# A change to a kernel

A Trainium2 kernel in raw Bass. Each change is traced through the code before it is run; then its result is given, and at the end why.

## The inputs

From the reference program:

~~~python
D_MODEL = 1024
BATCH = 1
SEQ = 256
DEPTH = 1
PLE_DIM = 256
EPS = 1e-6
GLA_HEADS = 4
GLA_DK = 128
GLA_DV = 256
GLA_QK_W = GLA_HEADS * GLA_DK
GLA_V_W = GLA_HEADS * GLA_DV
GLA_RANK = 16
GLA_TAU = 16.0
GLA_CHUNK = 64
ATT_GROUPS = ((128, 1), (512, 4), (2048, 16))
ATT_HEADS_PER_GROUP = 4
ATT_HEAD_DIM = 64
ATT_HEADS = ATT_HEADS_PER_GROUP * len(ATT_GROUPS)
ATT_W = ATT_HEADS * ATT_HEAD_DIM
ATT_OUT_W = ATT_HEADS_PER_GROUP * ATT_HEAD_DIM
ROT_DIM = ATT_HEAD_DIM // 4
ROPE_THETA = 500000.0
N_EXPERTS = 32
TOP_K = 4
D_EXPERT = D_MODEL
SWIGLU_ALPHA = 1.702
SWIGLU_LIMIT = 7.0
IN_SPLITS = (GLA_QK_W, GLA_QK_W, GLA_V_W, GLA_V_W, 2 * GLA_RANK, ATT_W, ATT_W, ATT_W, D_MODEL, D_MODEL)
IN_COLS = sum(IN_SPLITS)
kernel_name = 'hybrid_gla_dilated_moe_encoder'
_drawn_inputs = setup_inputs
def setup_inputs(seed: int = 0) -> dict:
    key = jax.random.key(seed)
    ks = jax.random.split(key, 24)
    f32 = jnp.float32
    nrm = lambda kk, shape, scale: jax.random.normal(kk, shape, f32) * scale
    gain = lambda kk, shape: 1.0 + 0.02 * jax.random.normal(kk, shape, f32)
    return {
        'x': nrm(ks[0], (BATCH, SEQ, D_MODEL), 1.0),
        'p': nrm(ks[1], (DEPTH, BATCH, SEQ, PLE_DIM), 1.0),
        'positions': jnp.tile(jnp.arange(SEQ, dtype=jnp.int32)[None, :], (BATCH, 1)),
        'norm_mix': gain(ks[2], (DEPTH, D_MODEL)),
        'w_in': nrm(ks[3], (DEPTH, D_MODEL, IN_COLS), D_MODEL ** -0.5),
        'gla_fgate_up': nrm(ks[4], (DEPTH, 2, GLA_RANK, GLA_QK_W), GLA_RANK ** -0.5),
        'gla_fgate_bias': nrm(ks[5], (DEPTH, 2, GLA_QK_W), 0.1),
        'gla_out_norm': gain(ks[6], (DEPTH, GLA_HEADS, GLA_DV)),
        'w_branch_gla': nrm(ks[7], (DEPTH, GLA_V_W, D_MODEL), GLA_V_W ** -0.5),
        'w_branch_attn': nrm(ks[8], (DEPTH, ATT_OUT_W, D_MODEL), ATT_OUT_W ** -0.5),
        'w_out': nrm(ks[9], (DEPTH, D_MODEL, D_MODEL), D_MODEL ** -0.5),
        'norm_ffn': gain(ks[10], (DEPTH, D_MODEL)),
        'router_w': nrm(ks[11], (DEPTH, D_MODEL, N_EXPERTS), D_MODEL ** -0.5),
        'router_b': nrm(ks[12], (DEPTH, N_EXPERTS), 0.01),
        'expert_w1': nrm(ks[13], (DEPTH, N_EXPERTS, D_MODEL, 2 * D_EXPERT), D_MODEL ** -0.5),
        'expert_b1': nrm(ks[14], (DEPTH, N_EXPERTS, 2 * D_EXPERT), 0.01),
        'expert_w2': nrm(ks[15], (DEPTH, N_EXPERTS, D_EXPERT, D_MODEL), D_EXPERT ** -0.5),
        'expert_b2': nrm(ks[16], (DEPTH, N_EXPERTS, D_MODEL), 0.01),
        'norm_ple': gain(ks[17], (DEPTH, D_MODEL)),
        'ple_gate_w': nrm(ks[18], (DEPTH, D_MODEL, D_MODEL), D_MODEL ** -0.5),
        'ple_proj': nrm(ks[19], (DEPTH, PLE_DIM, D_MODEL), PLE_DIM ** -0.5),
        'norm_final': gain(ks[20], (D_MODEL,)),
    }
def setup_inputs(seed=0):
    import zlib
    import numpy as np
    out = dict(_drawn_inputs(seed))
    spreads = {}
    factors = {'gla_out_norm': 3.437,
     'expert_b1': 8.0,
     'expert_b2': 8.0,
     'norm_ple': 152.118,
     'norm_final': 25.695}
    for name, (base, spread) in spreads.items():
        noise = np.random.default_rng([zlib.crc32(name.encode()), seed]).standard_normal(out[name].shape)
        drawn = base * np.exp(spread * noise) if base else spread * noise
        out[name] = jnp.asarray(drawn.astype(out[name].dtype))
    for name, factor in factors.items():
        out[name] = (out[name] * factor).astype(out[name].dtype)
    return out
~~~

## The kernel

This version passes the check below. Parts that the changes do not touch are left out, as marked.

~~~python
from contextlib import ExitStack
import math
import numpy as np
import concourse.bass as bass
from concourse import mybir
F32 = mybir.dt.float32
BF16 = mybir.dt.bfloat16
I32 = mybir.dt.int32
U32 = mybir.dt.uint32
ALU = mybir.AluOpType
ACT = mybir.ActivationFunctionType
AX = mybir.AxisListType.X
P = 128
D = 1024
SEQ = 256
NT = SEQ // P
KC = D // P
EPS = 1e-6
BANK = 512
GH, DK, DV = 4, 128, 256
RANK = 16
TAU = 16.0
CH = 64
NCH = SEQ // CH
AH, HD, GROUPS = 4, 64, 3
# ... lines 26 to 32 left out
NE, TOPK = 32, 4
# ... lines 34 to 38 left out
C_Q, C_K = 0, GH * DK
C_V = C_K + GH * DK
C_R = C_V + GH * DV
C_LOW = C_R + GH * DV
# ... lines 43 to 46 left out
SLABS = [(C_LOW, 2 * RANK, True), (C_Q, 512, True), (C_K, 512, True), (C_V, 512, False), (C_V + 512, 512, False),
         (C_QA, 512, False), (C_QA + 512, 512, False), (C_QA + 1024, 512, False),
         (C_VA, 512, False), (C_VA + 512, AW - 512, False), (C_R, 512, False), (C_R + 512, 512, False),
         (C_GA, 512, True), (C_GA + 512, 512, True), (C_GB, 512, True), (C_GB + 512, 512, True)]
# ... lines 51 to 54 left out
def build(nc, x, p, positions, norm_mix, w_in, fgate_up, fgate_bias, out_norm, w_gla, w_att, w_out, norm_ffn,
          router_w, router_b, w1, b1, w2, b2, norm_ple, ple_gate_w, ple_proj, norm_final, out):
    with ExitStack() as ctx:
        def sb(name, shape, dt=F32):
            return ctx.enter_context(nc.sbuf_tensor(name, shape, dt))
        def sem(name):
            return ctx.enter_context(nc.semaphore(name))
        RING = sb("RING", [P, WSLOTS, 2048])
        ringf = RING[:, :, :].rearrange("p s n -> p (s n)")
        AREA = sb("AREA", [P, 96 * 256])
        def at(kib, n):
            return AREA[:, kib * 256:kib * 256 + n]
# ... lines 67 to 70 left out
        W_A = slot(0, KC * D).rearrange("p (k n) -> p k n", k=KC)
# ... lines 72 to 92 left out
        X = at(0, 2048).rearrange("p (t d) -> p t d", t=NT)
        H = at(8, 2048).rearrange("p (t d) -> p t d", t=NT)
        HT = at(16, 2048).rearrange("p (k s) -> p k s", k=KC)
        QK_T = at(24, 2048)
        YT = at(24, 2048).rearrange("p (k s) -> p k s", k=KC)
        V = at(32, 2048).rearrange("p (t d) -> p t d", t=NT)
        R = at(40, 2048).rearrange("p (t d) -> p t d", t=NT)
        GA = at(48, 2048).rearrange("p (k s) -> p k s", k=KC)
        GB = at(56, 2048).rearrange("p (k s) -> p k s", k=KC)
        QKA = at(64, 3072).rearrange("p (t f) -> p t f", t=NT)
        VA = at(76, 1536).rearrange("p (t f) -> p t f", t=NT)
        AM = at(82, 1536).bitcast(I32).rearrange("p (t j) -> p t j", t=NT)
        W_B = at(88, 2048).rearrange("p (k n) -> p k n", k=2)
# ... lines 106 to 124 stand in the diff
        TRI = sb("TRI", [P, P])
        MF = sb("MF", [P, CH])
        MB = sb("MB", [P, CH])
        IOS = sb("IOS", [P, CAP])
        IO32 = sb("IO32", [P, NE])
        UB = sb("UB", [NE, D])
        VEC = slot(6, P)[0:40, :]
        COL = sb("COL", [P, 40])
        RW = sb("RW", [P, KC, NE])
        RB = sb("RB", [1, NE])
# ... lines 135 to 137 left out
        SS = sb("SS", [P, 16])
        POSI = sb("POSI", [P, NT], I32)
# ... lines 140 to 145 left out
        MX = sb("MX", [P, 4 * 8])
        LOG = sb("LOG", [P, NT, NE])
        TOP = sb("TOP", [P, NT, 8])
        TOPI = sb("TOPI", [P, NT, 8], U32)
        TOPF = sb("TOPF", [P, NT, 8])
        TW = sb("TW", [P, NT, 8])
        GATES = sb("GATES", [P, NT, NE])
        SEL = sb("SEL", [P, NT, NE])
        RANKS = sb("RANKS", [P, NT, NE])
        GATT = sb("GATT", [NE, SEQ])
        CNT = sb("CNT", [P, 1])
# ... lines 157 to 160 left out
        PS = ctx.enter_context(nc.psum_tensor("PS", [P, 8, BANK], F32))
        def bank(i, n=BANK, base=0):
            return PS[:, i, base:base + n]
# ... lines 164 to 173 stand in the diff
        vec_turned, cols_ready = sem("vec_turned"), sem("cols_ready")
        slab_done, slab_act, slab_dve, sil = sem("slab_done"), sem("slab_emptied_act"), sem("slab_emptied_dve"), sem("r_sigmoid")
        z_done, z_read, z_abs, lse_part, g_cum = sem("z_done"), sem("z_read"), sem("z_abs"), sem("z_log"), sem("g_cum")
        diff, expd, expd_used = sem("gla_diff"), sem("gla_exp"), sem("gla_exp_used")
        qt_ready, kst_ready, scores_done, st_ready = sem("qt_ready"), sem("kst_ready"), sem("gla_scores"), sem("st_ready")
        kst_turned, kstok_ready, kv_done, state_ready = sem("kst_turned"), sem("kstok_ready"), sem("kv_done"), sem("state_ready")
        o_done, o_sq, y_ready = sem("o_done"), sem("o_squares"), sem("y_ready")
        ang_ready, trig, rotated = sem("ang_ready"), sem("trig_ready"), sem("rotated")
        qka_turned, qkat_ready = sem("qka_turned"), sem("qkat_ready")
        att_s, att_masked, att_max, att_exp, att_prob = (sem(n) for n in ("att_scores", "att_masked", "att_max", "att_exp", "att_prob"))
        att_t, pt_ready, att_o, yat_ready = sem("att_turned"), sem("pt_ready"), sem("att_out"), sem("yat_ready")
        a_done, a_used, b_done, m_ready = sem("branch_a_done"), sem("branch_a_used"), sem("branch_b_done"), sem("merged")
        mix_done, x_mixed = sem("mix_done"), sem("x_mixed")
        p_turned, ptt_ready, pp_done, pp_ready = sem("p_turned"), sem("ptt_ready"), sem("pp_done"), sem("pp_ready")
        log_done, log_read, logits_max, top_exp = sem("log_done"), sem("log_read"), sem("top_ready"), sem("top_exp")
        sel_ready, rank_done, gatt_done, gatt_ready, b2_done = (sem(n) for n in ("sel_ready", "rank_done", "gatt_done", "gatt_ready", "b2_done"))
        flag_ready, b1p_ready, b2_added = sem("flag_ready"), sem("b1p_ready"), sem("b2_added")
        land = [sem(f"w_land{s}") for s in range(WSLOTS)]
        w_used = sem("w_used")
        onehot, gd_ready, tg_done, gt_ready = sem("onehot_ready"), sem("gd_ready"), sem("gd_turned"), sem("gt_ready")
        ga_done, ht_ready, hid_done, gate_in = sem("gathered"), sem("hte_ready"), sem("hid_done"), sem("gate_ready")
# ... lines 195 to 201 stand in the diff
                count[s.name] = count.get(s.name, 0) + 1
                ins.then_inc(s, 1)
                eng.wait_ge(s, count[s.name])
# ... lines 205 to 214 left out
                    body(q)
            eng.nop()
# ... lines 217 to 257 stand in the diff
                        eng.dma_start(RING[:, s, :], w1[0, e, s * P:(s + 1) * P, :]).then_inc(land[s], 16)
                    else:
                        eng.dma_start(RING[:, s, :].rearrange("p (a n) -> p a n", a=2),
                                      w2[0, e, (s - 8) * 2 * P:(s - 7) * 2 * P, :].rearrange("(a p) n -> p a n", p=P)
                                      ).then_inc(land[s], 16)
# ... lines 263 to 269 stand in the diff
                with eng.Fori(first, NE) as e:
                    for s in range(WSLOTS):
                        n = q * NE + e
# ... lines 273 to 276 left out
                        else:
# ... lines 278 to 288 stand in the diff
            step(eng.memset(UB[:, :], 0.0), u_zero)
            step(eng.memset(IDENT[:, :], 0.0))
# ... lines 291 to 298 left out
            for h in range(2):
                rows = slice(CH * h, CH * h + CH)
                step(eng.affine_select(out=MF[rows, :], in_=MF[rows, :], compare_op=ALU.is_ge, fill=0.0, base=0,
                                       pattern=[[1, CH]], channel_multiplier=-1))
                step(eng.affine_select(out=MB[rows, :], in_=MB[rows, :], compare_op=ALU.is_gt, fill=0.0, base=0,
                                       pattern=[[-1, CH]], channel_multiplier=1))
            step(eng.iota(IOS[:, :], pattern=[[1, CAP]], base=0, channel_multiplier=0, allow_small_or_imprecise_dtypes=True))
# ... lines 306 to 322 stand in the diff
                eng.wait_ge(slab_done, i + 1)
# ... lines 324 to 328 left out
            eng.wait_ge(z_done, 1)
            for c in range(8):
                ins = act(G_B0[:, c * SEQ:(c + 1) * SEQ], bank(4 + c // 2, SEQ, c % 2 * SEQ), ACT.Identity,
                          bias=COL[:, 32 + c:33 + c])
# ... lines 333 to 364 left out
            for t in range(NT):
                for h in range(GH):
                    step(act(YJUNK[:, 0:DV], PS[:, 4 + 2 * t + h // 2, h % 2 * DV:h % 2 * DV + DV], ACT.Square,
                             accum_out=SS[:, 4 + GH * t + h:5 + GH * t + h]), o_sq)
            eng.wait_ge(inv_ready, 2)
# ... lines 370 to 372 left out
            for n in range(6):
                eng.wait_ge(qka_turned, n + 1)
                step(act(QKAT[:, 2 * n:2 * n + 2, :].rearrange("p c s -> p (c s)"), bank(4 + n % 4), ACT.Copy), qkat_ready)
            def gates_a(i):
                b = slab_banks(i)
                dst = (GA, GA, GB, GB)[i - 12][:, 4 * (i % 2):4 * (i % 2) + 4, :]
                step(act(dst.rearrange("p k s -> p (k s)"), pair(b), ACT.Sigmoid), slab_act)
            def soft(h):
                for t in range(NT):
# ... lines 382 to 385 left out
                    step(act(PROB[t], SCO[t], ACT.Exp, scale=HD ** -0.5, bias=MX[:, 8 + u:9 + u],
                             accum_out=MX[:, 16 + u:17 + u]), att_exp)
# ... lines 388 to 403 left out
            soft(3)
# ... lines 405 to 420 stand in the diff
                act(SIG, GATE, ACT.Sigmoid, scale=ALPHA).then_inc(sig_ready, 1)
            def a_copy(n):
                eng.wait_ge(at_done, n)
                past(eng, oe_done, n - 1)
                act(AT, bank(5), ACT.Copy).then_inc(at_ready, 1)
            def out_copy(n):
                eng.wait_ge(oe_done, n)
                past(eng, sc_done, 2 * n - 2)
                act(OUTE, bank(4), ACT.Copy).then_inc(oe_ready, 1)
            def moe(q):
                def one(i):
# ... lines 432 to 435 left out
                    act(GT.rearrange("p e t s -> p (e t s)"), bank(4), ACT.Copy).then_inc(gt_ready, 1)
# ... lines 437 to 443 left out
                    one(i)
# ... lines 445 to 456 stand in the diff
            tt, ts, stt = eng.tensor_tensor, eng.tensor_scalar, eng.scalar_tensor_tensor
            def invert(s, n):
                step(ts(s, s, 1.0 / n, EPS, ALU.mult, ALU.add))
                step(eng.reciprocal(s, s), inv_ready)
                inverted[0] += 1
                eng.wait_ge(rms_ready, inverted[0])
# ... lines 463 to 467 left out
            def turn_copy(use, dst, col):
                for j in range(4):
                    eng.wait_ge(turned, 4 * use + j + 1)
                    step(tt(dst[:, 2 * j:2 * j + 2, :], bank(4 + j).rearrange("p (c s) -> p c s", c=2),
                            COL[:, col + 2 * j:col + 2 * j + 2].unsqueeze(2).broadcast_to([P, 2, SEQ]), ALU.mult), turn_read)
# ... lines 473 to 479 stand in the diff
            step(eng.tensor_copy(COL[:, :], bank(7, 40)), cols_ready)
            turn_copy(0, HT, 0)
            eng.wait_ge(slab_done, 1)
            step(eng.tensor_copy(LOWT[:, :], PS[0:2 * RANK, 0, 0:SEQ]), slab_dve)
            eng.wait_ge(pos_in, 16)
# ... lines 485 to 515 left out
            step(stt(out=G_B0, in0=G_B0, scalar=0.0, in1=G_B1, op0=ALU.min, op1=ALU.subtract))
            half = GH * SEQ
# ... lines 518 to 523 stand in the diff
            two = lambda v: v.rearrange("p (d f) -> p d f", d=2)
            def difference(refs, sign):
                for d in range(2):
                    b = chunks(G_B1, d)
                    ref = b[:, :, refs[d]:refs[d] + 1].broadcast_to([P, GH * NCH, CH])
                    x0, x1 = (b, ref) if sign > 0 else (ref, b)
# ... lines 530 to 553 stand in the diff
            for t in range(NT):
                t1, t2 = heads[:, t, :, 0:HALF], heads[:, t, :, HALF:ROT]
                cos, sin = (CS[:, v, t * HALF:(t + 1) * HALF].unsqueeze(1).broadcast_to([P, 2 * AHEADS, HALF]) for v in range(2))
# ... lines 557 to 616 left out
            def ya_copy(h):
                eng.wait_ge(att_o, h + 1)
                rows = slice(HD * (h % 2), HD * (h % 2) + HD)
                step(eng.tensor_copy(YAT[rows, h // 2, :], PS[rows, 6, 0:SEQ]), yat_ready)
            def branch_a(j):
                eng.wait_ge(a_done, j + 1)
# ... lines 623 to 637 left out
            for n in range(4):
                t, c = n // 2, n % 2
                eng.wait_ge(mix_done, n + 1)
# ... lines 641 to 669 stand in the diff
            step(tt(rk, rk, SEL[:, :, :].rearrange("p t e -> p (t e)"), ALU.mult))
# ... lines 671 to 678 stand in the diff
            def step1(ins):
# ... lines 680 to 687 left out
            def gathered(j, n):
                eng.wait_ge(ga_done, n)
                eng.tensor_copy(SELE[:, :, :], SELT[:, bass.ds(2 * j, 2)].unsqueeze(2).broadcast_to([P, 2, CAP])
                                ).then_inc(sele_ready, 1)
                tt(HTE, pair(2).rearrange("p (k s) -> p k s", k=KC),
                   COL[:, 8:16].unsqueeze(2).broadcast_to([P, KC, 2 * CAP]), ALU.mult).then_inc(ht_ready, 1)
            def swiglu(n):
# ... lines 695 to 697 left out
                ts(UP, hid[:, :, 1], LIMIT, -LIMIT, ALU.min, ALU.max).then_inc(hid_read, 1)
                eng.wait_ge(hid_read, n)
                stt(out=UP, in0=UP, scalar=1.0, in1=GATE, op0=ALU.add, op1=ALU.mult).then_inc(glu_part, 1)
# ... lines 701 to 703 left out
                tt(A, UP, SIG, ALU.mult).then_inc(a_ready, 1)
            def add_x(n, t):
                eng.wait_ge(sc_done, 2 * n - 1 + t)
                tt(X[:, t, :], X[:, t, :], pair(6), ALU.add).then_inc(x_added, 1)
            def moe(q):
                first = q * PAIRS
                if not isinstance(q, int):
                    ts(IOS[:, :], IOS[:, :], float(CAP), None, ALU.add).then_inc(ios_moved, 1)
                    eng.wait_ge(ios_moved, q)
                    eng.wait_ge(tg_done, first)
                    eng.wait_ge(gd_ready, first)
# ... lines 715 to 720 stand in the diff
                        eng.wait_ge(ga_done, m + 1)
# ... lines 722 to 734 left out
                one(0, False)
# ... lines 736 to 772 stand in the diff
            eng.wait_ge(iotas, 1)
            eng.wait_ge(vec_in, 80)
            eng.transpose(bank(7, 40), VEC[:, :], IDENT[0:40, 0:40]).then_inc(vec_turned, 1)
# ... lines 776 to 785 left out
            def slab(i):
                c0, w, by_feature = SLABS[i]
                eng.wait_ge(slab_in[i % 2], 16 * (i // 2 + 1))
                if i >= 2:
                    mine, n = emptied(i - 2)
                    eng.wait_ge(slab_dve if mine else slab_act, n)
                wv = SLAB[i % 2]
                if by_feature:
                    for c in range(-(-w // P)):
                        m = min(P, w - c * P)
                        for k in range(KC):
                            ins = mm(PS[0:m, 2 * (i % 2) + c // 2, c % 2 * SEQ:c % 2 * SEQ + SEQ], wv[:, k, c * P:c * P + m],
                                     HT[:, k, :], start=k == 0, stop=k == KC - 1)
                else:
                    for t in range(NT):
                        for k in range(KC):
                            ins = mm(bank(2 * (i % 2) + t, w), HT[:, k, t * P:(t + 1) * P], wv[:, k, 0:w],
                                     start=k == 0, stop=k == KC - 1)
                ins.then_inc(slab_done, 1)
# ... lines 805 to 807 left out
            eng.wait_ge(u_in, 32)
# ... lines 809 to 816 left out
            for d in range(2):
                for h in range(GH):
                    for c in range(NCH):
                        f = (d * GH + h) * SEQ + c * CH
                        rows = slice(c % 2 * CH, c % 2 * CH + CH)
# ... lines 822 to 834 left out
            eng.wait_ge(slab_dve, 3)
            eng.wait_ge(st_ready, 2)
            eng.wait_ge(kstok_ready, 4)
            for s in range(NCH - 1):
                for dh in range(DH):
                    d, h = dh // GH, dh % GH
                    c = s if d == 0 else NCH - 1 - s
                    rows = slice(c % 2 * CH, c % 2 * CH + CH)
# ... lines 843 to 850 left out
            for c in range(NCH):
                t, rows = c // 2, slice(c % 2 * CH, c % 2 * CH + CH)
                for h in range(GH):
# ... lines 854 to 857 left out
                    if c < NCH - 1:
                        f = (GH + h) * SEQ + c * CH
                        parts.append((QIN[:, f:f + CH], STATE[8 * (NCH - 2 - c) + GH + h]))
                    for n, (l, r) in enumerate(parts):
# ... lines 862 to 870 stand in the diff
                if n >= 4:
# ... lines 872 to 876 left out
                ins.then_inc(qka_turned, 1)
            def scores(h):
                rows = slice(HD * (h % 2), HD * (h % 2) + HD)
# ... lines 880 to 897 left out
            def head_out(h):
                eng.wait_ge(pt_ready, NT * h + NT)
                if h == 0:
                    eng.wait_ge(slab_dve, 5)
                rows = slice(HD * (h % 2), HD * (h % 2) + HD)
# ... lines 903 to 911 left out
            def branch_a(j):
                if j % 2 == 0:
                    eng.wait_ge(slab_act, emptied(14 + j // 2)[1])
                if j == 0:
                    eng.wait_ge(wa_in, 16)
# ... lines 917 to 941 left out
            eng.wait_ge(m_ready, 4)
            eng.wait_ge(wout_in, 16)
            for n in range(4):
                t, c = n // 2, n % 2
# ... lines 946 to 966 stand in the diff
                for k in range(KC):
# ... lines 968 to 974 stand in the diff
                if t:
                    mm(o, ONES[:, :], SEL[:, 0, :], start=False, stop=True)
# ... lines 977 to 992 stand in the diff
                for k in range(KC):
                    for t in range(NT):
                        ins = mm(PS[:, 2 + k // 4, k % 4 * P:k % 4 * P + P], H[:, t, k * P:(k + 1) * P],
# ... lines 996 to 1028 left out
            def scatter(n, e, t):
                eng.wait_ge(oe_ready, n)
                past(eng, x_added, 2 * n - 2 + t)
                for h in range(2):
                    ins = mm(bank(6 + h), GT[CAP * h:CAP * h + CAP, e, t, :], OUTE[CAP * h:CAP * h + CAP, :], start=True, stop=True)
                ins.then_inc(sc_done, 1)
# ... lines 1035 to 1040 stand in the diff
                    eng.wait_ge(ht_ready, m + 1)
# ... lines 1042 to 1047 stand in the diff
                    ins.then_inc(tg_done, 1)
                    if not last:
# ... lines 1050 to 1061 left out
                one(0, False)
                with eng.Fori(1, PAIRS - 1) as i:
# ... lines 1064 to 1069 stand in the diff
            eng.wait_ge(wg_in, 16)
# ... lines 1071 to 1077 stand in the diff
        "norm_ple", "ple_gate_w", "ple_proj", "norm_final"]
def kernel(**inputs):
# ... lines 1080 to 1093 left out
~~~

## The check

Each version is built for the chip and then run in the instruction-level simulator with its race detector on. The run must end, and the outputs must be finite and agree with the reference within bounds. A version can fail by a data race, a semaphore race, a deadlock, NaN or inf, wrong values, a read of memory that it has not written, or a refusal by the build. The simulator fills memory that was never written with NaN and refuses most reads of bytes that still belong to an earlier tile.

## Change 1, to the kernel above

~~~diff
--- before.py
+++ after.py
@@ -106,19 +106,19 @@
         ROTB = [at(8 + 2 * i, 384).rearrange("p (t h j) -> p t h j", t=NT, j=HALF) for i in range(4)]
         JUNK = at(16, 2048)
         YJUNK = at(8, 2048)
-        PP = at(24, 2048).rearrange("p (t d) -> p t d", t=NT)
         W_G = at(32, KC * D).rearrange("p (k n) -> p k n", k=KC)
-        B1S = at(56, 2048)
+        B1S = at(8, 2048)
         B1P = at(64, 1024).bitcast(BF16)
         HTE = at(68, 1024).rearrange("p (k s) -> p k s", k=KC)
         GT = at(72, 512).rearrange("p (e t s) -> p e t s", e=2, t=NT)
         GD = at(74, 512).rearrange("p (e t f) -> p e t f", e=2, t=NT)
         GATE, SIG, UP = at(76, 512), at(78, 512), at(80, 512)
+        HITS = at(76, NT * TOPK * NE)
         A, AT, OUTE = at(82, 512), at(84, 512), at(86, 512)
-        PTOK = at(82, 512).rearrange("p (t d) -> p t d", t=NT)
-        PTT = at(84, 512).rearrange("p (k s) -> p k s", k=2)
-        W_P = at(88, 2048).rearrange("p (k n) -> p k n", k=2)
-        NF = at(88, 1024)
+        PTOK = at(88, 512).rearrange("p (t d) -> p t d", t=NT)
+        PTT = at(90, 512).rearrange("p (k s) -> p k s", k=2)
+        W_P = at(24, 2048).rearrange("p (k n) -> p k n", k=2)
+        NF = at(92, 1024)
         ONEHOT = sb("ONEHOT", [P, NT, 2, CAP])
         IDENT = sb("IDENT", [P, P])
         ONES = sb("ONES", [P, P])
@@ -164,10 +164,11 @@
         def pair(i):
             return PS[:, i:i + 2, :].rearrange("p b n -> p (b n)")
         dve_step, act_step, pool_step = sem("dve_step"), sem("act_step"), sem("pool_step")
-        x_in, vec_in, small_in, pos_in = sem("x_in"), sem("vec_in"), sem("small_in"), sem("pos_in")
+        x_in = [sem("x_in0"), sem("x_in1")]
+        vec_in, small_in, pos_in = sem("vec_in"), sem("small_in"), sem("pos_in")
         slab_in = [sem("slab_in0"), sem("slab_in1")]
         wa_in, wb_in, wout_in, p_in, b1_in, b2_in = (sem(n) for n in ("wa_in", "wb_in", "wout_in", "p_in", "b1_in", "b2_in"))
-        wg_in, nf_in, u_in, out_done_dma = sem("wg_in"), sem("nf_in"), sem("u_in"), sem("out_written")
+        wg_in, nf_in, u_in, out_written = sem("wg_in"), sem("nf_in"), sem("u_in"), sem("out_written")
         u_zero, consts, iotas = sem("u_zero"), sem("consts"), sem("iotas")
         squares, h_ready, turned, turn_read = sem("squares"), sem("h_ready"), sem("turned"), sem("turn_read")
         inv_ready, rms_ready = sem("inverse_ready"), sem("rms_ready")
@@ -195,7 +196,7 @@
         hid_read, glu_part, sig_ready, a_ready = sem("hid_read"), sem("glu_part"), sem("sig_ready"), sem("a_ready")
         at_done, at_ready, oe_done, oe_ready = sem("a_turned"), sem("at_ready"), sem("expert_out"), sem("oute_ready")
         sc_done, x_added, pleg_done, ple_sig = sem("scattered"), sem("x_added"), sem("ple_gate_done"), sem("ple_sig")
-        fin_ready, x_final, sele_ready, ios_moved = sem("fin_ready"), sem("x_final"), sem("sele_ready"), sem("ios_moved")
+        gates_ready, fin_ready, x_final, sele_ready, ios_moved = sem("gates_ready"), sem("fin_ready"), sem("x_final"), sem("sele_ready"), sem("ios_moved")
         def steps(eng, own):
             count = {}
             def step(ins, s=own):
@@ -217,41 +218,34 @@
         block = ctx.enter_context(nc.Block())
         @block.sync
         def _(eng):
-            eng.dma_start(X, x[0].rearrange("(t p) d -> p t d", p=P)).then_inc(x_in, 16)
+            for t in range(NT):
+                eng.dma_start(X[:, t, :], x[0, t * P:(t + 1) * P, :]).then_inc(x_in[t], 16)
             def load_slab(i):
                 c0, w, _ = SLABS[i]
                 if i >= 2:
                     eng.wait_ge(slab_done, i - 1)
                 eng.dma_start(SLAB[i % 2][:, :, 0:w], w_in[0, :, c0:c0 + w].rearrange("(k p) n -> p k n", p=P)
                               ).then_inc(slab_in[i % 2], 16)
-            load_slab(0)
-            load_slab(1)
-            for i, v in enumerate((norm_mix[0], norm_ffn[0], norm_ple[0], out_norm[0].rearrange("a b -> (a b)"),
-                                   fgate_bias[0].rearrange("a b -> (a b)"))):
-                eng.dma_start(VEC[8 * i:8 * i + 8, :], v.rearrange("(k p) -> k p", p=P)).then_inc(vec_in, 16)
-            with nc.allow_non_contiguous_dma(reason="256 positions"):
-                eng.dma_start(POSI[:, :], positions[0].rearrange("(t p) -> p t", p=P)).then_inc(pos_in, 16)
-            eng.wait_ge(u_zero, 1)
-            for d in range(2):
-                eng.dma_start(UB[RANK * d:RANK * d + RANK, 512 * d:512 * d + 512], fgate_up[0, d]).then_inc(u_in, 16)
-            eng.dma_start(RW[:, :, :], router_w[0].rearrange("(k p) n -> p k n", p=P)).then_inc(small_in, 16)
-            eng.dma_start(RB[:, :], router_b).then_inc(small_in, 16)
+            for i in range(12):
+                load_slab(i)
             eng.dma_start(W_B, w_att[0].rearrange("(k p) n -> p k n", p=P)).then_inc(wb_in, 16)
-            for i in range(2, len(SLABS)):
+            eng.wait_ge(z_done, 1)
+            eng.dma_start(UB[:, :], b2[0]).then_inc(b2_in, 16)
+            load_slab(12)
+            eng.wait_ge(o_sq, 2 * GH)
+            for r in range(3):
+                eng.dma_start(B1S[32 * r:32 * r + 32, :], b1[0]).then_inc(b1_in, 16)
+            eng.wait_ge(y_ready, 8)
+            eng.dma_start(W_A, w_gla[0].rearrange("(k p) n -> p k n", p=P)).then_inc(wa_in, 16)
+            for i in range(13, len(SLABS)):
                 load_slab(i)
-                if i == 12:
-                    eng.wait_ge(y_ready, 8)
-                    eng.dma_start(W_A, w_gla[0].rearrange("(k p) n -> p k n", p=P)).then_inc(wa_in, 16)
             eng.wait_ge(slab_done, len(SLABS))
             eng.dma_start(W_OUT, w_out[0].rearrange("(k p) n -> p k n", p=P)).then_inc(wout_in, 16)
-            eng.wait_ge(z_done, 1)
-            eng.dma_start(UB[:, :], b2[0]).then_inc(b2_in, 16)
+            eng.wait_ge(a_done, 4)
+            eng.dma_start(W_P, ple_proj[0].rearrange("(k p) n -> p k n", p=P)).then_inc(p_in, 16)
             eng.wait_ge(b_done, 4)
-            eng.dma_start(W_P, ple_proj[0].rearrange("(k p) n -> p k n", p=P)).then_inc(p_in, 16)
             eng.dma_start(PTOK, p[0, 0].rearrange("(t p) d -> p t d", p=P)).then_inc(p_in, 16)
-            eng.wait_ge(m_ready, 4)
-            for r in range(3):
-                eng.dma_start(B1S[32 * r:32 * r + 32, :], b1[0]).then_inc(b1_in, 16)
+            eng.dma_start(NF, norm_final.rearrange("(a n) -> a n", a=1).to_broadcast([P, D])).then_inc(nf_in, 16)
             def load_expert(e, slots):
                 for s in slots:
                     if s < 8:
@@ -263,7 +257,6 @@
             load_expert(0, range(0, 8))
             eng.wait_ge(mix_done, 4)
             load_expert(0, range(8, WSLOTS))
-            eng.wait_ge(b1p_ready, 3)
             eng.dma_start(W_G, ple_gate_w[0].rearrange("(k p) n -> p k n", p=P)).then_inc(wg_in, 16)
             def experts(q):
                 first = 1 if isinstance(q, int) else 0
@@ -278,11 +271,10 @@
                             eng.wait_ge(w_used, (n - 1) * (WSLOTS - 2) + (s + 1 if s < 7 else s))
                         load_expert(e, [s])
             runtime_pass(eng, experts)
-            eng.wait_ge(pp_ready, 1)
-            eng.dma_start(NF, norm_final.rearrange("(a n) -> a n", a=1).to_broadcast([P, D])).then_inc(nf_in, 16)
-            eng.wait_ge(fin_ready, 1)
-            eng.dma_start(out[0].rearrange("(t p) d -> p t d", p=P), X).then_inc(out_done_dma, 16)
-            eng.wait_ge(out_done_dma, 16)
+            for t in range(NT):
+                eng.wait_ge(fin_ready, t + 1)
+                eng.dma_start(out[0, t * P:(t + 1) * P, :], X[:, t, :]).then_inc(out_written, 16)
+            eng.wait_ge(out_written, 16 * NT)
         @block.gpsimd
         def _(eng):
             step = steps(eng, pool_step)
@@ -306,17 +298,37 @@
             step(eng.iota(IO32[:, :], pattern=[[1, NE]], base=0, channel_multiplier=0, allow_small_or_imprecise_dtypes=True))
             step(eng.iota(IOT, pattern=[[-P, NT], [1, SEQ]], base=0, channel_multiplier=-1))
             step(eng.iota(SELI[:, 0, :], pattern=[[-1, NE]], base=NE, channel_multiplier=1), iotas)
+            eng.wait_ge(b1_in, 48)
+            eng.wait_ge(qka_turned, 6)
+            step(eng.memset(B1P, 0.0))
+            for r in range(3):
+                rows = slice(32 * r, 32 * r + 32)
+                for part in range(r + 1):
+                    step(eng.tensor_copy(B1P[rows, :], B1S[rows, :]), b1p_ready if part == r else pool_step)
+                    if part < r:
+                        step(eng.tensor_tensor(B1S[rows, :], B1S[rows, :], B1P[rows, :], ALU.subtract))
         @block.scalar
         def _(eng):
             step = steps(eng, act_step)
             act = eng.activation
             def sum_squares(col, junk, n):
                 for t in range(NT):
+                    if n == 1:
+                        eng.wait_ge(x_in[t], 16)
                     step(act(junk[:, t * D:(t + 1) * D], X[:, t, :], ACT.Square, accum_out=SS[:, col + t:col + t + 1]), squares)
                 eng.wait_ge(inv_ready, n)
                 step(act(SS[:, col:col + NT], SS[:, col:col + NT], ACT.Sqrt), rms_ready)
-            eng.wait_ge(x_in, 16)
+            for i, v in enumerate((norm_mix[0], norm_ffn[0], norm_ple[0], out_norm[0].rearrange("a b -> (a b)"),
+                                   fgate_bias[0].rearrange("a b -> (a b)"))):
+                eng.dma_start(VEC[8 * i:8 * i + 8, :], v.rearrange("(k p) -> k p", p=P)).then_inc(vec_in, 16)
             sum_squares(0, JUNK, 1)
+            with nc.allow_non_contiguous_dma(reason="256 positions"):
+                eng.dma_start(POSI[:, :], positions[0].rearrange("(t p) -> p t", p=P)).then_inc(pos_in, 16)
+            eng.wait_ge(u_zero, 1)
+            for d in range(2):
+                eng.dma_start(UB[RANK * d:RANK * d + RANK, 512 * d:512 * d + 512], fgate_up[0, d]).then_inc(u_in, 16)
+            eng.dma_start(RW[:, :, :], router_w[0].rearrange("(k p) n -> p k n", p=P)).then_inc(small_in, 16)
+            eng.dma_start(RB[:, :], router_b).then_inc(small_in, 16)
             eng.wait_ge(ang_ready, 1)
             step(act(CS[:, :, :], ANG[:, :, :], ACT.Sin), trig)
             def slab_banks(i):
@@ -405,16 +417,12 @@
             pt_copy(3)
             eng.wait_ge(x_mixed, 4)
             sum_squares(2, JUNK, 3)
-            eng.wait_ge(p_turned, 1)
-            step(act(PTT.rearrange("p k s -> p (k s)"), bank(0), ACT.Copy), ptt_ready)
-            eng.wait_ge(pp_done, 1)
-            for t in range(NT):
-                ins = act(PP[:, t, :], pair(2 * t), ACT.Copy)
-            step(ins, pp_ready)
             eng.wait_ge(logits_max, 1)
             for t in range(NT):
                 ins = act(TW[:, t, 0:TOPK], TOP[:, t, 0:TOPK], ACT.Exp, bias=MX[:, t:t + 1], accum_out=MX[:, 2 + t:3 + t])
             step(ins, top_exp)
+            eng.wait_ge(p_turned, 1)
+            step(act(PTT.rearrange("p k s -> p (k s)"), bank(7), ACT.Copy), ptt_ready)
             def sigmoid(n):
                 eng.wait_ge(gate_in, n)
                 past(eng, a_ready, n - 1)
@@ -445,12 +453,15 @@
             runtime_pass(eng, moe)
             eng.wait_ge(x_final, 1)
             sum_squares(12, YJUNK, 4)
-            for n in range(4):
-                t, c = n // 2, n % 2
-                eng.wait_ge(pleg_done, n + 1)
-                step(act(H[:, t, c * 512:c * 512 + 512], bank(n), ACT.Sigmoid), ple_sig)
-            eng.wait_ge(x_final, 2)
-            sum_squares(14, YJUNK, 5)
+            for t in range(NT):
+                for c in range(2):
+                    n = 2 * t + c
+                    eng.wait_ge(pleg_done, n + 1)
+                    step(act(H[:, t, c * 512:c * 512 + 512], bank(4 + n), ACT.Sigmoid), ple_sig)
+                eng.wait_ge(x_final, 2 + t)
+                step(act(H[:, t, :], X[:, t, :], ACT.Square, accum_out=SS[:, 14 + t:15 + t]), squares)
+                eng.wait_ge(inv_ready, 5 + t)
+                step(act(SS[:, 14 + t:15 + t], SS[:, 14 + t:15 + t], ACT.Sqrt), rms_ready)
         @block.vector
         def _(eng):
             step = steps(eng, dve_step)
@@ -473,7 +484,8 @@
             for j in range(HALF):
                 ins = eng.memset(INVF[:, j:j + 1], float(np.float32(THETA) ** np.float32(-2.0 * j / ROT)))
             step(ins)
-            eng.wait_ge(x_in, 16)
+            for t in range(NT):
+                eng.wait_ge(x_in[t], 16)
             eng.wait_ge(squares, 2)
             normed(0)
             eng.wait_ge(vec_turned, 1)
@@ -518,6 +530,12 @@
             step(eng.tensor_tensor_scan(G_B1[:, 0:half], RESET, G_B0[:, 0:half], 0.0, ALU.mult, ALU.add))
             step(eng.tensor_tensor_scan(G_B1[:, 2 * half - 1:half - 1:-1], RESET, G_B0[:, 2 * half - 1:half - 1:-1],
                                         0.0, ALU.mult, ALU.add), g_cum)
+            def empty_to(i, dst):
+                eng.wait_ge(slab_done, i + 1)
+                w = SLABS[i][1]
+                for t in range(NT):
+                    ins = eng.tensor_copy(dst[:, t, :], bank(2 * (i % 2) + t, w))
+                step(ins, slab_dve)
             chunks = lambda v, d: v[:, d * half:(d + 1) * half].rearrange("p (c i) -> p c i", i=CH)
             q2 = QK_T[:, 0:half].unsqueeze(1).broadcast_to([P, 2, half])
             k2 = QK_T[:, half:2 * half].unsqueeze(1).broadcast_to([P, 2, half])
@@ -530,24 +548,18 @@
                     ins = tt(chunks(G_D, d), x0, x1, ALU.subtract)
                 step(ins, diff)
             difference((CH // 2 - 1, CH // 2), 1)
+            empty_to(3, V[:, :, 0:512])
             eng.wait_ge(slab_act, 2)
             eng.wait_ge(expd, 1)
             step(tt(two(QT_), two(G_E), q2, ALU.mult), expd_used)
             eng.wait_ge(expd, 2)
             step(tt(two(KT_), two(G_B0), k2, ALU.mult), qt_ready)
             difference((CH - 1, 0), -1)
+            empty_to(4, V[:, :, 512:1024])
             eng.wait_ge(expd, 3)
             step(tt(two(QIN), two(G_E), q2, ALU.mult), expd_used)
             eng.wait_ge(expd, 4)
             step(tt(two(KST), two(G_B0), k2, ALU.mult), kst_ready)
-            def empty_to(i, dst):
-                eng.wait_ge(slab_done, i + 1)
-                w = SLABS[i][1]
-                for t in range(NT):
-                    ins = eng.tensor_copy(dst[:, t, :], bank(2 * (i % 2) + t, w))
-                step(ins, slab_dve)
-            empty_to(3, V[:, :, 0:512])
-            empty_to(4, V[:, :, 512:1024])
             eng.wait_ge(trig, 1)
             eng.wait_ge(slab_act, 5)
             heads = QKA.rearrange("p t (h e) -> p t h e", e=HD)
@@ -641,29 +653,26 @@
                 xv = X[:, t, c * 512:c * 512 + 512]
                 step(tt(xv, xv, bank(4 + n), ALU.add), x_mixed)
             eng.wait_ge(squares, 4)
+            eng.wait_ge(b1p_ready, 3)
             normed(2)
             turn_copy(2, HT, 8)
             eng.wait_ge(log_done, 1)
-            step(eng.tensor_copy(LOG[:, :, :].rearrange("p t e -> p (t e)"), bank(0, NT * NE)))
+            step(eng.tensor_copy(LOG[:, :, :].rearrange("p t e -> p (t e)"), bank(0, NT * NE)), log_read)
             for t in range(NT):
                 step(eng.max(TOP[:, t, :], LOG[:, t, :]))
                 step(eng.max_index(TOPI[:, t, :], TOP[:, t, :], LOG[:, t, :]))
             step(eng.tensor_copy(TOPF[:, :, :], TOPI[:, :, :]))
             step(ts(MX[:, 0:NT], TOP[:, :, 0], -1.0, None, ALU.mult), logits_max)
+            four = [P, NT, TOPK, NE]
+            hit = HITS.rearrange("p (t k e) -> p t k e", t=NT, k=TOPK)
+            step(tt(hit, IO32[:, :].unsqueeze(1).unsqueeze(1).broadcast_to(four),
+                    TOPF[:, :, 0:TOPK].unsqueeze(3).broadcast_to(four), ALU.is_equal))
+            step(eng.reduce_sum(SEL[:, :, :], HITS.rearrange("p (t k e) -> p t e k", t=NT, k=TOPK), AX), sel_ready)
             eng.wait_ge(top_exp, 1)
             step(eng.reciprocal(MX[:, 4:4 + NT], MX[:, 2:2 + NT]))
-            for t in range(NT):
-                step(ts(TW[:, t, 0:TOPK], TW[:, t, 0:TOPK], MX[:, 4 + t:5 + t], None, ALU.mult))
-                for k in range(TOPK):
-                    idx, w = TOPF[:, t, k:k + 1], TW[:, t, k:k + 1]
-                    if k == 0:
-                        step(ts(GATES[:, t, :], IO32[:, :], idx, w, ALU.is_equal, ALU.mult))
-                        step(ts(SEL[:, t, :], IO32[:, :], idx, None, ALU.is_equal))
-                    else:
-                        step(ts(RANKS[:, t, :], IO32[:, :], idx, w, ALU.is_equal, ALU.mult))
-                        step(tt(GATES[:, t, :], GATES[:, t, :], RANKS[:, t, :], ALU.add))
-                        step(stt(out=SEL[:, t, :], in0=IO32[:, :], scalar=idx, in1=SEL[:, t, :], op0=ALU.is_equal, op1=ALU.add),
-                             sel_ready if k == TOPK - 1 else dve_step)
+            step(tt(TW[:, :, 0:TOPK], TW[:, :, 0:TOPK], MX[:, 4:4 + NT].unsqueeze(2).broadcast_to([P, NT, TOPK]), ALU.mult))
+            step(tt(hit, hit, TW[:, :, 0:TOPK].unsqueeze(3).broadcast_to(four), ALU.mult))
+            step(eng.reduce_sum(GATES[:, :, :], HITS.rearrange("p (t k e) -> p t e k", t=NT, k=TOPK), AX), gates_ready)
             eng.wait_ge(rank_done, 1)
             rk = RANKS[:, :, :].rearrange("p t e -> p (t e)")
             step(ts(rk, bank(1, NT * NE), 1.0, None, ALU.add))
@@ -671,8 +680,6 @@
             step(ts(rk, rk, -1.0, None, ALU.add))
             step(eng.reduce_max(CNT[:, :], bank(1, NE, NT * NE), AX))
             step(eng.tensor_copy(CNTI[:, :], CNT[:, :]), flag_ready)
-            eng.wait_ge(gatt_done, 1)
-            step(eng.tensor_copy(GATT[:, :], PS[0:NE, 2, 0:SEQ]), gatt_ready)
             def choose(j):
                 step1(tt(ONEHOT[:, :, :, :], IOS[:, :].unsqueeze(1).unsqueeze(1).broadcast_to([P, NT, 2, CAP]),
                          RANKS[:, :, bass.ds(2 * j, 2)].unsqueeze(3).broadcast_to([P, NT, 2, CAP]), ALU.is_equal))
@@ -715,6 +722,14 @@
                 choose(0)
                 weigh(0, first + 1)
                 gathered(0, first + 1)
+                if isinstance(q, int):
+                    eng.wait_ge(gatt_done, 1)
+                    step(eng.tensor_copy(GATT[:, :], PS[0:NE, 0, 0:SEQ]), gatt_ready)
+                    for n in range(4):
+                        t, c = n // 2, n % 2
+                        eng.wait_ge(b2_done, n + 1)
+                        xv = X[:, t, c * 512:c * 512 + 512]
+                        step(tt(xv, xv, bank(4 + n), ALU.add), b2_added)
                 def one(i, last):
                     m = first + i
                     if not last:
@@ -736,37 +751,22 @@
                 with eng.Fori(1, PAIRS - 1) as i:
                     one(i, False)
                 one(PAIRS - 1, True)
-            eng.wait_ge(b1_in, 48)
-            step(eng.memset(B1P, 0.0))
-            for r in range(3):
-                rows = slice(32 * r, 32 * r + 32)
-                for part in range(r + 1):
-                    step(eng.tensor_copy(B1P[rows, :], B1S[rows, :]), b1p_ready if part == r else dve_step)
-                    if part < r:
-                        step(tt(B1S[rows, :], B1S[rows, :], B1P[rows, :], ALU.subtract))
-            for n in range(4):
-                t, c = n // 2, n % 2
-                eng.wait_ge(b2_done, n + 1)
-                xv = X[:, t, c * 512:c * 512 + 512]
-                step(tt(xv, xv, bank(4 + n), ALU.add), b2_added)
             runtime_pass(eng, moe)
             step(eng.memset(CNT[:, :], 0.0), x_final)
             eng.wait_ge(squares, 6)
             normed(12)
             turn_copy(3, HT, 16)
-            for n in range(4):
-                t, c = n // 2, n % 2
-                cols = slice(c * 512, c * 512 + 512)
-                eng.wait_ge(ple_sig, n + 1)
-                step(tt(H[:, t, cols], H[:, t, cols], PP[:, t, cols], ALU.mult))
-                step(tt(X[:, t, cols], X[:, t, cols], H[:, t, cols], ALU.add))
-            step(eng.memset(CNT[:, :], 0.0), x_final)
-            eng.wait_ge(squares, 8)
             eng.wait_ge(nf_in, 16)
-            invert(SS[:, 14:14 + NT], D)
-            for t in range(NT):
-                ins = stt(out=X[:, t, :], in0=X[:, t, :], scalar=SS[:, 14 + t:15 + t], in1=NF, op0=ALU.mult, op1=ALU.mult)
-            ins.then_inc(fin_ready, 1)
+            for t in range(NT):
+                for c in range(2):
+                    n = 2 * t + c
+                    cols = slice(c * 512, c * 512 + 512)
+                    eng.wait_ge(ple_sig, n + 1)
+                    step(tt(H[:, t, cols], H[:, t, cols], bank(n), ALU.mult))
+                    step(tt(X[:, t, cols], X[:, t, cols], H[:, t, cols], ALU.add), x_final if c else dve_step)
+                eng.wait_ge(squares, 7 + t)
+                invert(SS[:, 14 + t:15 + t], D)
+                step(stt(out=X[:, t, :], in0=X[:, t, :], scalar=SS[:, 14 + t:15 + t], in1=NF, op0=ALU.mult, op1=ALU.mult), fin_ready)
         @block.tensor
         def _(eng):
             mm = eng.matmul
@@ -862,9 +862,9 @@
                         ins = mm(o, l, r, start=n == 0, stop=n == len(parts) - 1)
             ins.then_inc(o_done, 1)
             slab(11)
+            slab(12)
             eng.wait_ge(y_ready, 8)
             turn(1, R)
-            slab(12)
             eng.wait_ge(rotated, 2)
             eng.wait_ge(turn_read, 8)
             for n in range(6):
@@ -946,21 +946,9 @@
                 for k in range(KC):
                     ins = mm(bank(4 + n), GA[:, k, t * P:(t + 1) * P], W_OUT[:, k, c * 512:c * 512 + 512], start=k == 0, stop=k == KC - 1)
                 ins.then_inc(mix_done, 1)
-            eng.wait_ge(p_in, 32)
-            for c in range(2):
-                for t in range(NT):
-                    ins = eng.transpose(bank(0, P, c * SEQ + t * P), PTOK[:, t, c * P:(c + 1) * P], IDENT[:, :])
-            ins.then_inc(p_turned, 1)
-            eng.wait_ge(ptt_ready, 1)
-            for t in range(NT):
-                for c in range(2):
-                    for k in range(2):
-                        ins = mm(bank(2 * t + c), PTT[:, k, t * P:(t + 1) * P], W_P[:, k, c * 512:c * 512 + 512], start=k == 0, stop=k == 1)
-            ins.then_inc(pp_done, 1)
             eng.wait_ge(h_ready, 4)
             turn(2, H)
             eng.wait_ge(turn_read, 12)
-            eng.wait_ge(pp_ready, 1)
             eng.wait_ge(small_in, 32)
             for t in range(NT):
                 o = bank(0, NE, t * NE)
@@ -968,7 +956,13 @@
                     mm(o, HT[:, k, t * P:(t + 1) * P], RW[:, k, :], start=k == 0, stop=False)
                 ins = mm(o, ONES[0:1, :], RB[:, :], start=False, stop=True)
             ins.then_inc(log_done, 1)
-            eng.wait_ge(sel_ready, NT)
+            eng.wait_ge(p_in, 32)
+            eng.wait_ge(log_read, 1)
+            for c in range(2):
+                for t in range(NT):
+                    ins = eng.transpose(bank(7, P, c * SEQ + t * P), PTOK[:, t, c * P:(c + 1) * P], IDENT[:, :])
+            ins.then_inc(p_turned, 1)
+            eng.wait_ge(sel_ready, 1)
             for t in range(NT):
                 o = bank(1, NE, t * NE)
                 mm(o, TRI[:, :], SEL[:, t, :], start=True, stop=t == 0)
@@ -977,16 +971,6 @@
             for t in range(NT):
                 ins = mm(bank(1, NE, NT * NE), ONES[:, :], SEL[:, t, :], start=t == 0, stop=t == NT - 1)
             ins.then_inc(rank_done, 1)
-            for t in range(NT):
-                ins = eng.transpose(PS[0:NE, 2, t * P:(t + 1) * P], GATES[:, t, :], IDENT[:, :])
-            ins.then_inc(gatt_done, 1)
-            eng.wait_ge(gatt_ready, 1)
-            eng.wait_ge(b2_in, 16)
-            for n in range(4):
-                t, c = n // 2, n % 2
-                mm(bank(4 + n), GATT[:, t * P:(t + 1) * P], UB[:, c * 512:c * 512 + 512], start=True, stop=True).then_inc(b2_done, 1)
-            eng.wait_ge(b1p_ready, 3)
-            eng.wait_ge(b2_added, 4)
             def gather(n):
                 eng.wait_ge(onehot, n)
                 past(eng, ht_ready, n - 1)
@@ -1035,6 +1019,19 @@
             def moe(q):
                 first = q * PAIRS
                 gather(first + 1)
+                if isinstance(q, int):
+                    eng.wait_ge(gates_ready, 1)
+                    for t in range(NT):
+                        ins = eng.transpose(PS[0:NE, 0, t * P:(t + 1) * P], GATES[:, t, :], IDENT[:, :])
+                    ins.then_inc(gatt_done, 1)
+                    eng.wait_ge(gatt_ready, 1)
+                    eng.wait_ge(b2_in, 16)
+                    eng.wait_ge(ptt_ready, 1)
+                    for n in range(4):
+                        t, c = n // 2, n % 2
+                        mm(bank(4 + n), GATT[:, t * P:(t + 1) * P], UB[:, c * 512:c * 512 + 512], start=True, stop=True
+                           ).then_inc(b2_done, 1)
+                    eng.wait_ge(b1p_ready, 3)
                 def one(i, last):
                     m = first + i
                     n = 2 * m
@@ -1042,6 +1039,8 @@
                     hidden(n + 1, 0)
                     eng.wait_ge(gd_ready, m + 1)
                     past(eng, oe_ready, n)
+                    if isinstance(m, int):
+                        eng.wait_ge(b2_added, 4)
                     for e in range(2):
                         for t in range(NT):
                             ins = eng.transpose(bank(4, P, (2 * e + t) * P), GD[:, e, t, :], IDENT[:, :])
@@ -1064,6 +1063,11 @@
                     one(i, False)
                 one(PAIRS - 1, True)
             runtime_pass(eng, moe)
+            eng.wait_ge(p_in, 32)
+            for t in range(NT):
+                for c in range(2):
+                    for k in range(2):
+                        mm(bank(2 * t + c), PTT[:, k, t * P:(t + 1) * P], W_P[:, k, c * 512:c * 512 + 512], start=k == 0, stop=k == 1)
             eng.wait_ge(h_ready, 6)
             turn(3, H)
             eng.wait_ge(turn_read, 16)
@@ -1071,7 +1075,7 @@
             for n in range(4):
                 t, c = n // 2, n % 2
                 for k in range(KC):
-                    ins = mm(bank(n), HT[:, k, t * P:(t + 1) * P], W_G[:, k, c * 512:c * 512 + 512], start=k == 0, stop=k == KC - 1)
+                    ins = mm(bank(4 + n), HT[:, k, t * P:(t + 1) * P], W_G[:, k, c * 512:c * 512 + 512], start=k == 0, stop=k == KC - 1)
                 ins.then_inc(pleg_done, 1)
 _INS = ["x", "p", "positions", "norm_mix", "w_in", "gla_fgate_up", "gla_fgate_bias", "gla_out_norm", "w_branch_gla",
         "w_branch_attn", "w_out", "norm_ffn", "router_w", "router_b", "expert_w1", "expert_b1", "expert_w2", "expert_b2",
~~~

### Trace

1. Hunks in order.
- Area map: `B1S` 56→8, `W_P` 88→24, `PTOK` 82→88, `PTT` 84→90, `NF` 88→92 (KiB). `PP` goes, `HITS` is new at 76.
- Semaphores: `x_in` becomes two, `out_written` is renamed, `gates_ready` is new.
- Sync: X is loaded in halves, slabs 0..11 come first, small loads leave. The `b2`, `B1S` and `W_P` loads move. The waits on `m_ready`, `b1p_ready` and `pp_ready` go. The output is written in halves.
- GpSimd builds `B1P`.
- Scalar issues the small loads, copies `PTT` from bank 7, and finishes per t.
- Vector: `empty_to(3)` and `empty_to(4)` come earlier, routing goes through `HITS`, `GATT` and the b2 adds move inside `moe`, and the tail runs per t.
- Tensor: slab(12) comes before `turn(1, R)`, the p transposes use bank 7, gatt uses bank 0, the p product goes to banks 0..3 after the experts, and the ple gate goes to banks 4..7.

2. X halves. Scalar waits `x_in[t]` before each Square when `n == 1`. Vector waits both before `normed(0)`. Each semaphore has one DMA and a wait at 16, so partial counts cannot satisfy it.

3. Small loads on scalar. Five `VEC` loads give 80, and tensor waits 80. `POSI` is issued after `inv_ready` 1. Does vector need it to produce that? Its `pos_in` wait stands after `turn_copy(0, HT, 0)`, so no cycle. `UB` waits `u_zero` from gpsimd's start. `u_in` 32 and `small_in` 32 each match two DMAs.

4. Sync order. `load_slab(11)` needs `slab_done` 10. `b2` overwrites `UB` after `z_done` 1, and scalar reads all eight z pieces after that same count, so the gate matmuls have ended. `load_slab(12)` needs `slab_done` 11, then `o_sq` 8 follows. Tensor increments `o_done` before slab(11), so o_sq does not depend on slab 12 or 13.

5. `B1S` at 8..16 KiB meets `H`, `ROTB` (8, 10, 12, 14) and `YJUNK`. The first H was transposed before slab 0. The YJUNK squares number 2·4 = 8, and each is a step on `o_sq`. Could rotation still be using ROTB? o_done follows `eng.wait_ge(st_ready, 2)`. The masked scores come from PSUM, and gpsimd has no PSUM access. No st_ready step appears in vector's printed code between `kst_ready` and the rotation, so it falls after that loop. The producing lines are left out, but program order points that way. The later H write in `normed(2)` stands behind `b1p_ready` 3.

6. `B1P` at 64..68 lies in `QKA`. Gpsimd waits `qka_turned` 6, the last of `range(6)`. Trips: r=0 one copy (b1p 1); r=1 copy, subtract, copy (2); r=2 ends at 3. Each is a step with a completion wait, which also meets the Trainium skill's GPSIMD page on Pool-to-Pool dependences. Operands are all in SBUF. Tensor waits 3 before the first `one`.

7. `W_P` at 24..32 over `YT`: issued after `a_done` 4. Branch A has j = 0..3 (vector waits `j + 1`, slabs 14 and 15 gate pairs of j), so YT reads are over. PTOK 88..90, PTT 90..92 and NF 92..96 all lie in `W_B` and disjoint from each other; the DMAs follow `b_done` 4 and the PTT write follows p_turned. `OUTE` ends at 88.

8. `W_G` covers 32..64. It follows `mix_done` 4, which follows the merge and every GA read. `B1S` and its b1p wait no longer concern that range.

9. The expert-0 load of slots 0..7 now follows `b_done` 4 without `m_ready` 4. Does the merge read the ring? GA and GB are in the area and the branch results are in PSUM. The merge lines 623-637 are left out, so a ring scratch there cannot be excluded, but nothing printed names one.

10. Early `empty_to(3)` and `empty_to(4)`. The slab_dve order stays LOWT, 3, 4, giving 1, 2, 3. They wait slab_done 4 before `qt_ready` and 5 before `kst_ready`. A cycle would need tensor to wait qt_ready before slab(3), or kst_ready before slab(4); those lines (809-816, 822-834) are left out. The later `eng.wait_ge(slab_dve, 3)` fits the slabs being issued before it. This place stays partly open.

11. slab(12) before `turn(1, R)` writes banks 0,1, while turn and o use 4..7. It waits for slab 10 to be emptied, whose producers need slab_done 11, already given.

12. Routing. `HITS` is 2·4·32 = 256 values, 76..77 KiB, in VA's range after attention and before `GATE` is written. Shapes are [P,2,4,32], the same rank as the ONEHOT operation. The reduction over k gives [P,2,32]. Indices per token are distinct, so SEL is 0/1 and GATES holds one weight per hit. TW columns 0..3 are written by Exp before use. `sel_ready` becomes 1 and tensor waits 1. The second multiply runs after SEL's completion.

13. PSUM before the experts. Logits are in bank 0, after the merge and turn_read 12. The p transposes use bank 7, free by turn_read 12. Ranks are in bank 1. gather writes banks 2,3. gatt then writes bank 0 after log_read. b2 writes 4..7 after `ptt_ready`, which protects bank 7. Bank 4 transposes in `one(0)` wait `b2_added` 4 since m is the integer 0; later trips follow it. Tensor waits gatt_ready before its first `hidden`, and RANKS was read before onehot.

14. Cycle check. Scalar: top_exp, then p_turned (tensor issues it before sel_ready), then ptt_ready. Vector: gathered(0, 1), gatt_done, four b2 adds. Tensor: gather, gates_ready, gatt, b2. Each wait has an earlier producer. In runtime passes q is not an integer, so these blocks are not repeated.

15. Tail. The p product fills banks 0..3 after the last expert, whose hidden and gathered values were consumed before A and HTE could be used. The gate fills 4..7 after turn_read 16. Counts: x_final 1, then 2 and 3; squares 6, then 7 and 8; inv_ready and rms_ready 5 and 6; fin_ready 1 and 2. For t=0, scalar's Square overwrites `H[:, 0, :]` only after x_final 2, when vector's H reads have completed. Vector's invert then waits squares 7 and rms_ready 5, both produced by scalar before t=1. Each multiply has one PSUM input. ple_sig follows pleg_done on a later matmul, and the Trainium skill's TensorE page states that MATMULs complete in program order, so bank n is filled. Output waits 32 for two DMAs.

16. Weighing. No fault appears in the printed lines. The residual risk is in the unseen slab order of step 10 and the unseen merge of step 9. The riskiest new access is the `B1S` load onto H/ROTB/YJUNK, closed by `eng.wait_ge(o_sq, 2 * GH)` on one side and `eng.wait_ge(b1p_ready, 3)` before `normed(2)` on the other. The forecast is a pass.

Verdict before the run: it passes the check (chance of passing: 82 in 100).

### Result

The version passed the check.

## Why change 1 passed

A near version failed with a data race:

~~~text
RaceCondition: Single-core race (core 0)
WRITE(AREA) without proper synchronization with prior op READ(AREA) which is Pool instruction #23, but this WRITE is only synchronized with Pool instructions through #21.
Prior Instruction I-391 :  PL TensorCopy wait:S[pool_step]>=15 out=[dt.bfloat16@AREA_set+32768:[[49152, 32], [1, 2048]]] in=[dt.float32@AREA_set+2048:[[24576, 32], [1, 2048]]]  update:S[b1p_ready]++1
[cut]
~~~

From that version to this one:

~~~diff
--- before.py
+++ after.py
@@ -423,5 +423,5 @@
             step(ins, top_exp)
             eng.wait_ge(p_turned, 1)
-            step(act(PTT.rearrange("p k s -> p (k s)"), bank(0), ACT.Copy), ptt_ready)
+            step(act(PTT.rearrange("p k s -> p (k s)"), bank(7), ACT.Copy), ptt_ready)
             def sigmoid(n):
                 eng.wait_ge(gate_in, n)
@@ -654,4 +654,5 @@
                 step(tt(xv, xv, bank(4 + n), ALU.add), x_mixed)
             eng.wait_ge(squares, 4)
+            eng.wait_ge(b1p_ready, 3)
             normed(2)
             turn_copy(2, HT, 8)
@@ -960,5 +961,5 @@
             for c in range(2):
                 for t in range(NT):
-                    ins = eng.transpose(bank(0, P, c * SEQ + t * P), PTOK[:, t, c * P:(c + 1) * P], IDENT[:, :])
+                    ins = eng.transpose(bank(7, P, c * SEQ + t * P), PTOK[:, t, c * P:(c + 1) * P], IDENT[:, :])
             ins.then_inc(p_turned, 1)
             eng.wait_ge(sel_ready, 1)
@@ -1026,4 +1027,5 @@
                     eng.wait_ge(gatt_ready, 1)
                     eng.wait_ge(b2_in, 16)
+                    eng.wait_ge(ptt_ready, 1)
                     for n in range(4):
                         t, c = n // 2, n % 2
@@ -1031,5 +1033,4 @@
                            ).then_inc(b2_done, 1)
                     eng.wait_ge(b1p_ready, 3)
-                    eng.wait_ge(ptt_ready, 1)
                 def one(i, last):
                     m = first + i
~~~

The riskiest move puts `B1S` at 8 KiB, on the bytes of `H`, while the building of `B1P` goes to GpSimd. Vector's `normed(2)` then rewrites `H`. Nothing else before that write makes Vector wait for Pool's reads of `B1S`. The `b1_in` wait and the copies that Vector used to make stood after `normed(2)`, when `B1S` lay at 56 KiB, off the bytes of `H`.

The line that keeps it right is `eng.wait_ge(b1p_ready, 3)`, directly before `normed(2)`. The loop makes six copies and three subtracts, each a step that waits for its own completion, and the third `b1p_ready` increment is on the last copy. Count 3 therefore covers every access to `B1S`.

The near version lacked that wait there. The other lines of the diff move the p transposes from bank 0 to bank 7 and Tensor's `ptt_ready` wait ahead of the b2 matmuls; they do not order Vector's write of `H` behind Pool's reads. The message names the prior read, I-391: a Pool TensorCopy from float32 `AREA_set+2048`, which is 8 KiB, over 32 partitions, to bf16 `+32768`, which is 64 KiB, updating `b1p_ready`. That is the r = 0 copy of `B1S` to `B1P`, Pool instruction #23. The write was ordered only through #21. The writer is cut from the message; it is likely `normed(2)`. Tensor's own `b1p_ready` wait, inside `moe`, comes after the logits that need this `H`, too late to protect the bytes.

The deciding rule, that a cross-engine overwrite needs a wait on the reader's completion, comes from the message, and the semaphore design in the code serves it. On the other side, `eng.wait_ge(o_sq, 2 * GH)` holds the `B1S` load behind the `YJUNK` squares.

On a chip. No chip run of this version is shown, and a pass in the simulator leaves that open.

The trace in hindsight. Steps 5 and 6 decided it, and step 16 named the exact line that the near run shows to be needed. Recounted: `o_sq` reaches 8, `b1p_ready` 3, `squares` 6 then 7 and 8. 

Step 5 (rotation before `st_ready`), step 9 (no ring scratch in the merge) and step 10 (slabs 3 and 4 not held behind `qt_ready` or `kst_ready`) rested on left-out lines. The pass settles, for the simulator, that no deadlock follows from the early `empty_to` calls and that no race was reported for the earlier ring load or the `ROTB` overlap. It does not show which unseen line orders them.

To carry over. When a staging buffer is moved onto another buffer's bytes and its reader to another engine, check that the next writer of those bytes waits for that reader's last increment, not merely that the consumer of the result does.
